# Expert loop rescheduling: weight prefetch order, PSUM banks of the token gather, and the position of the capacity-overflow pass

A Trainium2 kernel in Tile, reviewed for correctness before it was run.

## The reference

~~~python
import math
import jax, jax.numpy as jnp
from jax import lax
import numpy as np
D_MODEL = 2048
BATCH = 1
SEQ = 256
DEPTH = 1
CHUNK = 64
D_MIX = D_MODEL
ATT_HEADS = 8
ATT_HEAD_DIM = 128
D_ATT = ATT_HEADS * ATT_HEAD_DIM
Q_BLOCK = 128
SSD_HEADS = 16
SSD_HEAD_DIM = 64
D_SSD = SSD_HEADS * SSD_HEAD_DIM
SSD_GROUPS = 4
SSD_STATE = 128
CONV_WIDTH = 4
D_CONV = D_SSD + 2 * SSD_GROUPS * SSD_STATE
IN_SPLITS = (D_ATT, 2 * D_ATT, 3 * D_ATT, 3 * D_ATT + ATT_HEADS,
             3 * D_ATT + ATT_HEADS + D_SSD,
             3 * D_ATT + ATT_HEADS + D_SSD + D_CONV)
D_IN_PROJ = 3 * D_ATT + ATT_HEADS + D_SSD + D_CONV + SSD_HEADS
N_EXPERTS = 16
N_EXPERT_GROUPS = 4
EXPERTS_PER_GROUP = N_EXPERTS // N_EXPERT_GROUPS
TOP_GROUPS = 1
TOP_K = 2
D_EXPERT = 1024
PLE_DIM = 256
DEEPNORM_ALPHA = (2 * DEPTH) ** 0.25
DEEPNORM_BETA = (8 * DEPTH) ** -0.25
LN_EPS = 1e-5
RMS_EPS = 1e-5
kernel_name = "fox_ssd_hybrid_deepnorm_moe"
def layer_norm(x, g, b):
    xf = x.astype(jnp.float32)
    mu = xf.mean(-1, keepdims=True)
    var = jnp.square(xf - mu).mean(-1, keepdims=True)
    return ((xf - mu) * lax.rsqrt(var + LN_EPS) * g + b).astype(x.dtype)
def forgetting_attention(q, k, v, log_f):
    b, s, h, dh = q.shape
    f_cum = jnp.transpose(jnp.cumsum(log_f, axis=1), (0, 2, 1))
    pos = jnp.arange(s)
    scale = dh ** -0.5
    def block(i):
        start = i * Q_BLOCK
        qb = lax.dynamic_slice_in_dim(q, start, Q_BLOCK, axis=1)
        fq = lax.dynamic_slice_in_dim(f_cum, start, Q_BLOCK, axis=2)
        qpos = start + jnp.arange(Q_BLOCK)
        logits = jnp.einsum('bqhd,bkhd->bhqk', qb, k,
                            preferred_element_type=jnp.float32) * scale
        logits = logits + fq[..., :, None] - f_cum[..., None, :]
        logits = jnp.where(pos[None, :] <= qpos[:, None], logits, -jnp.inf)
        probs = jax.nn.softmax(logits, axis=-1)
        return jnp.einsum('bhqk,bkhd->bqhd', probs.astype(v.dtype), v)
    out = lax.map(block, jnp.arange(s // Q_BLOCK))
    return jnp.moveaxis(out, 0, 1).reshape(b, s, h * dh)
def causal_depthwise_conv(u, w, bias):
    c = u.shape[-1]
    k = w.shape[0]
    out = lax.conv_general_dilated(u, w[:, None, :], window_strides=(1,),
                                   padding=[(k - 1, 0)],
                                   dimension_numbers=('NWC', 'WIO', 'NWC'),
                                   feature_group_count=c)
    return out + bias
def ssd_scan(xh, dt, a, bm, cm):
    f32 = jnp.float32
    b, s, h, p = xh.shape
    g, n = bm.shape[2], bm.shape[3]
    r = h // g
    nc = s // CHUNK
    xc = xh.reshape(b, nc, CHUNK, g, r, p).astype(f32)
    dtc = dt.reshape(b, nc, CHUNK, g, r)
    bc = bm.reshape(b, nc, CHUNK, g, n).astype(f32)
    cc = cm.reshape(b, nc, CHUNK, g, n).astype(f32)
    a_cum = jnp.cumsum(dtc * a.reshape(g, r), axis=2)
    seg = a_cum[:, :, :, None] - a_cum[:, :, None, :]
    causal = jnp.tril(jnp.ones((CHUNK, CHUNK), dtype=bool))[:, :, None, None]
    decay = jnp.exp(jnp.where(causal, seg, -jnp.inf))
    cb = jnp.einsum('bcign,bcjgn->bcijg', cc, bc)
    y_diag = jnp.einsum('bcijg,bcijgr,bcjgr,bcjgrp->bcigrp', cb, decay, dtc, xc)
    decay_to_end = jnp.exp(a_cum[:, :, -1:] - a_cum)
    states = jnp.einsum('bcjgn,bcjgr,bcjgrp->bcgrpn', bc, decay_to_end * dtc, xc)
    chunk_decay = jnp.exp(a_cum[:, :, -1])
    def step(hstate, inp):
        st, dec = inp
        return hstate * dec[..., None, None] + st, hstate
    h0 = jnp.zeros((b, g, r, p, n), f32)
    _, prev = lax.scan(step, h0, (jnp.moveaxis(states, 1, 0),
                                  jnp.moveaxis(chunk_decay, 1, 0)))
    prev = jnp.moveaxis(prev, 0, 1)
    y_off = jnp.einsum('bcign,bcgrpn,bcigr->bcigrp', cc, prev, jnp.exp(a_cum))
    return (y_diag + y_off).reshape(b, s, h, p)
def hybrid_mixer(x, w_in, b_forget, conv_w, conv_b, dt_bias, a_log, d_skip,
                 ssd_norm_w, w_out):
    f32 = jnp.float32
    b, s, _ = x.shape
    proj = jnp.einsum('bsd,de->bse', x, w_in)
    q, k, v, f_logit, z, xbc, dt_raw = jnp.split(proj, IN_SPLITS, axis=-1)
    qh = q.reshape(b, s, ATT_HEADS, ATT_HEAD_DIM)
    kh = k.reshape(b, s, ATT_HEADS, ATT_HEAD_DIM)
    vh = v.reshape(b, s, ATT_HEADS, ATT_HEAD_DIM)
    log_f = jax.nn.log_sigmoid((f_logit + b_forget).astype(f32))
    att = forgetting_attention(qh, kh, vh, log_f)
    xbc = jax.nn.silu(causal_depthwise_conv(xbc, conv_w, conv_b))
    xs, bm, cm = jnp.split(xbc, (D_SSD, D_SSD + SSD_GROUPS * SSD_STATE), axis=-1)
    dt = jax.nn.softplus((dt_raw + dt_bias).astype(f32))
    a = -jnp.exp(a_log.astype(f32))
    xh = xs.reshape(b, s, SSD_HEADS, SSD_HEAD_DIM)
    y = ssd_scan(xh, dt, a,
                 bm.reshape(b, s, SSD_GROUPS, SSD_STATE),
                 cm.reshape(b, s, SSD_GROUPS, SSD_STATE))
    y = y + d_skip.astype(f32)[:, None] * xh.astype(f32)
    yg = (y.reshape(b, s, D_SSD) * jax.nn.silu(z.astype(f32))).reshape(b, s, SSD_GROUPS, -1)
    yg = yg * lax.rsqrt(jnp.mean(jnp.square(yg), -1, keepdims=True) + RMS_EPS)
    ssd = (yg.reshape(b, s, D_SSD) * ssd_norm_w).astype(x.dtype)
    mixed = jnp.concatenate([att.astype(x.dtype), ssd], axis=-1)
    return jnp.einsum('bse,ed->bsd', mixed, w_out)
def routed_experts(x, w_router, router_bias, w_gate, w_up, w_down):
    f32 = jnp.float32
    b, s, d = x.shape
    xt = x.reshape(b * s, d)
    scores = jax.nn.sigmoid(jnp.einsum('td,de->te', xt, w_router,
                                       preferred_element_type=f32))
    biased = (scores + router_bias.astype(f32)).reshape(-1, N_EXPERT_GROUPS, EXPERTS_PER_GROUP)
    group_score = lax.top_k(biased, 2)[0].sum(-1)
    _, top_group = lax.top_k(group_score, TOP_GROUPS)
    group_mask = (top_group[:, :, None] == jnp.arange(N_EXPERT_GROUPS)).any(axis=1)
    masked = jnp.where(group_mask[:, :, None], biased, -jnp.inf).reshape(-1, N_EXPERTS)
    _, top_idx = lax.top_k(masked, TOP_K)
    top_w = jnp.take_along_axis(scores, top_idx, axis=-1)
    top_w = top_w / top_w.sum(-1, keepdims=True)
    combine = jnp.einsum('tk,tke->te', top_w, jax.nn.one_hot(top_idx, N_EXPERTS, dtype=f32))
    out = jnp.zeros((b * s, d), f32)
    for e in range(N_EXPERTS):
        hid = jax.nn.silu(xt @ w_gate[e]) * (xt @ w_up[e])
        out = out + combine[:, e:e + 1] * (hid @ w_down[e])
    return out.reshape(b, s, d).astype(x.dtype)
def per_layer_embedding(x, p_i, w_ple, w_ple_gate):
    gate = jax.nn.sigmoid(jnp.einsum('bsd,de->bse', x, w_ple_gate))
    return gate * jnp.einsum('bsk,kd->bsd', p_i, w_ple)
def setup_inputs(seed: int = 0) -> dict:
    key = jax.random.key(seed)
    ks = jax.random.split(key, 24)
    f32 = jnp.float32
    nrm = lambda k, shape: jax.random.normal(k, shape, f32)
    x = nrm(ks[0], (BATCH, SEQ, D_MODEL))
    p = nrm(ks[1], (DEPTH, BATCH, SEQ, PLE_DIM))
    col_scale = jnp.concatenate([
        jnp.ones((2 * D_ATT,), f32),
        jnp.full((D_ATT,), DEEPNORM_BETA, f32),
        jnp.ones((D_IN_PROJ - 3 * D_ATT,), f32)])
    w_in = nrm(ks[2], (DEPTH, D_MODEL, D_IN_PROJ)) * D_MODEL ** -0.5 * col_scale
    b_forget = jax.random.uniform(ks[3], (DEPTH, ATT_HEADS), f32, 1.0, 5.0)
    conv_w = nrm(ks[4], (DEPTH, CONV_WIDTH, D_CONV)) * CONV_WIDTH ** -0.5
    conv_b = 0.02 * nrm(ks[5], (DEPTH, D_CONV))
    dt0 = jnp.exp(jax.random.uniform(ks[6], (DEPTH, SSD_HEADS), f32,
                                     math.log(1e-3), math.log(1e-1)))
    dt_bias = dt0 + jnp.log(-jnp.expm1(-dt0))
    a_log = jnp.log(jax.random.uniform(ks[7], (DEPTH, SSD_HEADS), f32, 1.0, 16.0))
    d_skip = 1.0 + 0.1 * nrm(ks[8], (DEPTH, SSD_HEADS))
    ssd_norm_w = 1.0 + 0.1 * nrm(ks[9], (DEPTH, D_SSD))
    w_out = nrm(ks[10], (DEPTH, D_MIX, D_MODEL)) * D_MIX ** -0.5 * DEEPNORM_BETA
    ln1_g = 1.0 + 0.05 * nrm(ks[11], (DEPTH, D_MODEL))
    ln1_b = 0.02 * nrm(ks[12], (DEPTH, D_MODEL))
    w_router = nrm(ks[13], (D_MODEL, N_EXPERTS)) * D_MODEL ** -0.5
    router_bias = 0.01 * nrm(ks[14], (N_EXPERTS,))
    w_gate = nrm(ks[15], (DEPTH, N_EXPERTS, D_MODEL, D_EXPERT)) * D_MODEL ** -0.5
    w_up = nrm(ks[16], (DEPTH, N_EXPERTS, D_MODEL, D_EXPERT)) * D_MODEL ** -0.5 * DEEPNORM_BETA
    w_down = nrm(ks[17], (DEPTH, N_EXPERTS, D_EXPERT, D_MODEL)) * D_EXPERT ** -0.5 * DEEPNORM_BETA
    w_ple = nrm(ks[18], (DEPTH, PLE_DIM, D_MODEL)) * PLE_DIM ** -0.5
    w_ple_gate = nrm(ks[19], (DEPTH, D_MODEL, D_MODEL)) * D_MODEL ** -0.5
    ln2_g = 1.0 + 0.05 * nrm(ks[20], (DEPTH, D_MODEL))
    ln2_b = 0.02 * nrm(ks[21], (DEPTH, D_MODEL))
    return {"x": x, "p": p, "w_in": w_in, "b_forget": b_forget,
            "conv_w": conv_w, "conv_b": conv_b, "dt_bias": dt_bias,
            "a_log": a_log, "d_skip": d_skip, "ssd_norm_w": ssd_norm_w,
            "w_out": w_out, "ln1_g": ln1_g, "ln1_b": ln1_b,
            "w_router": w_router, "router_bias": router_bias,
            "w_gate": w_gate, "w_up": w_up, "w_down": w_down,
            "w_ple": w_ple, "w_ple_gate": w_ple_gate,
            "ln2_g": ln2_g, "ln2_b": ln2_b}
def reference(x, p, w_in, b_forget, conv_w, conv_b, dt_bias, a_log, d_skip,
              ssd_norm_w, w_out, ln1_g, ln1_b, w_router, router_bias,
              w_gate, w_up, w_down, w_ple, w_ple_gate, ln2_g, ln2_b):
    h = x
    for i in range(DEPTH):
        mix = hybrid_mixer(h, w_in[i], b_forget[i], conv_w[i], conv_b[i],
                           dt_bias[i], a_log[i], d_skip[i], ssd_norm_w[i], w_out[i])
        h = layer_norm(DEEPNORM_ALPHA * h + mix, ln1_g[i], ln1_b[i])
        moe = routed_experts(h, w_router, router_bias, w_gate[i], w_up[i], w_down[i])
        ple = per_layer_embedding(h, p[i], w_ple[i], w_ple_gate[i])
        h = layer_norm(DEEPNORM_ALPHA * h + moe + ple, ln2_g[i], ln2_b[i])
    return h
_drawn_inputs = setup_inputs
def setup_inputs(seed=0):
    import zlib
    import numpy as np
    out = dict(_drawn_inputs(seed))
    spreads = {}
    factors = {'conv_b': 3.918, 'ln2_b': 2.772}
    for name, (base, spread) in spreads.items():
        noise = np.random.default_rng([zlib.crc32(name.encode()), seed]).standard_normal(out[name].shape)
        drawn = base * np.exp(spread * noise) if base else spread * noise
        out[name] = __import__('jax').numpy.asarray(drawn.astype(out[name].dtype))
    for name, factor in factors.items():
        out[name] = (out[name] * factor).astype(out[name].dtype)
    return out
~~~

## The kernel before

This version passed the check below.

Parts that the change does not touch are left out, as marked.

~~~python
from contextlib import ExitStack, contextmanager
import concourse.bass as bass
import concourse.tile as tile
from concourse import mybir
from concourse._compat import with_exitstack
F32 = mybir.dt.float32
F32R = mybir.dt.float32r
AF = mybir.ActivationFunctionType
OP = mybir.AluOpType
AX = mybir.AxisListType
PSUM = bass.MemoryType.PSUM
S, DM, NT = 256, 2048, 2
KB = DM // 128
NH, HD = 8, 128
SH, SP, SG = 16, 64, 4
NE, FE, CAP = 16, 1024, 64
C_F, C_Z, C_XBC, C_DT = 3072, 3080, 4104, 6152
ALPHA = 2.0 ** 0.25
BIG = 3.0e38
TAIL_POOL = (0, 2, 4)
WB = 3
RING0, RING1, RING2, RING3 = 4, 2, 2, 4
R = 4
PLE_AT = (3, 6, 9, 12)
RES_AT = (2, 4, 5, 7)
LN2_AT = 13
PLE_PARTS = ((0, 4), (4, 12), (12, 16))
OV_AT = 7
def bcast(src, offset, pattern, parts=128):
    return bass.AP(tensor=src.tensor, offset=src.offset + offset, ap=[[0, parts]] + pattern)
class Front:
    pass
class Ring:
    def __init__(self):
        self.loads, self.n, self.pools, self.spare, self.tiles = [], 0, [], [], {}
        self.once = None
    def add(self, pool, bufs):
        self.pools.append((pool, bufs))
        self.spare += [len(self.pools) - 1] * bufs
    def tile(self, j):
        pool, bufs = self.pools[j]
        return pool.tile([128, 4096], F32, name=f"ring{j}", tag=f"ring{j}", bufs=bufs)
    def fill(self, n=100):
        while self.spare and n and self.n < len(self.loads):
            j = self.spare.pop(0)
            key, load = self.loads[self.n]
            self.n += 1
            n -= 1
            t = self.tile(j)
            load(t)
            self.tiles[key] = (t, j)
    def take(self, key):
        t, j = self.tiles.pop(key)
        if j != self.once:
            self.spare.append(j)
        return t
def plan_loads(nc, ring, i):
    def rows(src, row0, nrow, col0, ncol):
        return lambda t: nc.sync.dma_start(
            t[:, :nrow // 128 * ncol].rearrange("p (k f) -> p k f", f=ncol),
            src[row0:row0 + nrow, col0:col0 + ncol].rearrange("(k p) f -> p k f", p=128))
    def wide(src, b, r):
        return lambda t: nc.sync.dma_start(t, src[b * 128 * r:(b + 1) * 128 * r, :].rearrange("(p r) f -> p (r f)", r=r))
    def gate_part(g, c):
        cs = slice(c * 512, (c + 1) * 512)
        k0, k1 = PLE_PARTS[g]
        def load(t):
            v = t.rearrange("p (k f) -> p k f", f=512)
            for k in range(k0, k1, R):
                nc.sync.dma_start(v[:, k - k0:k - k0 + R, :],
                                  i["w_ple_gate"][0][k * 128:(k + R) * 128, cs].rearrange("(p r) f -> p r f", r=R))
            if k1 == KB:
                nc.sync.dma_start(v[:, k1 - k0:k1 - k0 + 2, :], i["w_ple"][0][:, cs].rearrange("(k p) f -> p k f", p=128))
        return load
    def quarter(src, q):
        def load(t):
            v = t.rearrange("p (k d f) -> p k d f", d=2, f=256)
            for b in range(4):
                for dh in range(2):
                    nc.sync.dma_start(
                        v[:, 2 * b:2 * b + 2, dh, :],
                        src[b * 256:(b + 1) * 256, dh * 1024 + q * 256:dh * 1024 + (q + 1) * 256]
                        .rearrange("(p r) f -> p r f", r=2))
        return load
    L = ring.loads
    L.append(("p", rows(i["p"][0, 0], 0, 256, 0, 256)))
    for e in range(NE):
        if e in PLE_AT:
            c = PLE_AT.index(e)
            L += [(("pg", c, g), gate_part(g, c)) for g in range(3)]
        for k in range(4):
            L.append((("g", e, k), wide(i["w_gate"][0, e], k, R)))
            L.append((("u", e, k), wide(i["w_up"][0, e], k, R)))
        if e < NE - 1:
            L += [(("d", e, k), wide(i["w_down"][0, e], k, 2)) for k in range(4)]
        else:
            L += [(("d", e, q), quarter(i["w_down"][0, e], q)) for q in range(4)]
def front(ctx, tc, i, dbg=lambda *a: None):
    nc = tc.nc
    const = ctx.enter_context(tc.tile_pool(name="const", bufs=1))
    ring = Ring()
    fr0 = ExitStack()
    ring0 = fr0.enter_context(tc.tile_pool(name="ring0", bufs=1))
    dram = ctx.enter_context(tc.tile_pool(name="dram", bufs=1, space=bass.MemoryType.DRAM))
    fr = Front()
    fr.const, fr.ring, fr.dram = const, ring, dram
    plan_loads(nc, ring, i)
    es_mix, es_xt, es_tm, es_ps = (ExitStack() for _ in range(4))
    mixp = es_mix.enter_context(tc.tile_pool(name="mixp", bufs=1))
    xtp = es_xt.enter_context(tc.tile_pool(name="xtp", bufs=1, side="right"))
    psum = es_ps.enter_context(tc.tile_pool(name="psum", bufs=1, space=PSUM))
    tmp_x = es_tm.enter_context(tc.tile_pool(name="tm", bufs=1))
    ident = const.tile([128, 128], F32, name="ident")
    ones = const.tile([128, 128], F32, name="ones")
    nc.gpsimd.memset(ones, 1.0)
    nc.gpsimd.affine_select(ident, ones, pattern=[[-1, 128]], compare_op=OP.is_equal, fill=0.0,
                            base=0, channel_multiplier=1)
    fr.ident, fr.ones = ident, ones
    x = i["x"]
    win = i["w_in"]
    bias24 = mixp.tile([128, 24], F32, name="bias24")
    nc.gpsimd.dma_start(bias24[:, :8], bcast(i["b_forget"], 0, [[1, 8]]))
    nc.gpsimd.dma_start(bias24[:, 8:], bcast(i["dt_bias"], 0, [[1, 16]]))
    nega = mixp.tile([128, SH], F32, name="nega")
    nc.gpsimd.dma_start(nega, bcast(i["a_log"], 0, [[1, 16]]))
    dskip = mixp.tile([128, SH], F32, name="dskip")
    nc.gpsimd.dma_start(dskip, bcast(i["d_skip"], 0, [[1, 16]]))
    cw = mixp.tile([88, 128], F32, name="cw")
    nc.gpsimd.dma_start(cw[0:64], i["conv_w"][0].rearrange("r (b f) -> (r b) f", f=128))
    nc.gpsimd.dma_start(cw[64:80], i["conv_b"][0].rearrange("(b f) -> b f", f=128))
    nc.gpsimd.dma_start(cw[80:88], i["ssd_norm_w"][0].rearrange("(b f) -> b f", f=128))
    lnT = const.tile([128, 2, KB], F32, name="lnT")
    for j, n in enumerate(("ln1_g", "ln1_b")):
        nc.gpsimd.dma_start(lnT[:, j, :].rearrange("p (b r) -> p b r", r=R),
                            i[n][0].rearrange("(b p r) -> p b r", p=128, r=R))
    fr.lnT = lnT
    fr.wr = const.tile([128, KB, 32], F32, name="wr")
    nc.gpsimd.memset(fr.wr, 0.0)
    for r in range(R):
        nc.gpsimd.dma_start(fr.wr.rearrange("p (b r) e -> p r b e", r=R)[:, r, :, :NE],
                            i["w_router"].rearrange("(b p r) e -> p r b e", p=128, r=R)[:, r])
    fr.rb = const.tile([128, NE], F32, name="rb")
    nc.gpsimd.dma_start(fr.rb, bcast(i["router_bias"], 0, [[1, NE]]))
    xq = [tmp_x.tile([128, 4, 128], F32, name="xq", tag="tm", bufs=6) for _ in range(8)]
    xh = [xtp.tile([128, 4, 256], F32R, name=f"xh{c}") for c in range(4)]
    xl = [xtp.tile([128, 4, 256], F32R, name=f"xl{c}") for c in range(4)]
    def x_quarter(c):
        for t in range(NT):
            nc.sync.dma_start(xq[2 * c + t], x[0, t * 128:(t + 1) * 128, c * 512:(c + 1) * 512]
                              .rearrange("p (k f) -> p k f", f=128))
            ps = psum.tile([128, 4, 128], F32, name="pst", tag="tp", bufs=4)
            for k in range(4):
                nc.tensor.transpose(ps[:, k, :], xq[2 * c + t][:, k, :], ident)
            hs = xh[c][:, :, t * 128:(t + 1) * 128]
            nc.scalar.activation(hs, ps, AF.Copy)
            nc.vector.tensor_tensor(xl[c][:, :, t * 128:(t + 1) * 128], ps, hs.bitcast(F32), op=OP.subtract)
    def load_w(src, row0, nrow, col0, ncol, behind=False):
        t = ring0.tile([128, 2048], F32, name="ring0", tag="ring0", bufs=RING0)
        v = t[:, :nrow // 128 * ncol].rearrange("p (k f) -> p k f", f=ncol)
        dma = nc.sync.dma_start(v, src[row0:row0 + nrow, col0:col0 + ncol].rearrange("(k p) f -> p k f", p=128))
        if behind:
            with tc.issue_after(dma.ins):
                ring.fill(1)
        return v
    def split_w(v, nk, ncol):
        n = nk * ncol
        wh = mixp.tile([128, 1024], F32R, name="wh", tag="wh", bufs=WB)
        wl = mixp.tile([128, 1024], F32R, name="wl", tag="wl", bufs=WB)
        h = wh[:, :n].rearrange("p (k f) -> p k f", f=ncol)
        l = wl[:, :n].rearrange("p (k f) -> p k f", f=ncol)
        nc.scalar.activation(h, v, AF.Copy)
        nc.vector.tensor_tensor(l, v, h.bitcast(F32), op=OP.subtract)
        return h, l
    def mm3(ps, ah, al, bh, bl, first, last):
        nc.tensor.matmul(ps, ah, bh, start=first, stop=False)
        nc.tensor.matmul(ps, ah, bl, start=False, stop=False)
        nc.tensor.matmul(ps, al, bh, start=False, stop=last)
    def xT(k, t):
        c, r = divmod(k, 4)
        sl = slice(t * 128, (t + 1) * 128)
        return xh[c][:, r, sl], xl[c][:, r, sl]
    def proj(col0, first=False):
        ps = [psum.tile([128, 512], F32, name="pj", tag="pj", bufs=4) for _ in range(NT)]
        for g in range(4):
            if first:
                x_quarter(g)
            w = load_w(win[0], g * 512, 512, col0, 512)
            for s in range(2):
                bh, bl = split_w(w[:, 2 * s:2 * s + 2, :], 2, 512)
                for r in range(2):
                    k = 4 * g + 2 * s + r
                    for t in range(NT):
                        ah, al = xT(k, t)
                        mm3(ps[t], ah, al, bh[:, r, :], bl[:, r, :], k == 0, k == KB - 1)
        return ps
    def tm_copy(ps, name, func=AF.Copy):
        o = tmp_x.tile([128, NT, 512], F32, name=name, tag="tm", bufs=6)
        for t in range(NT):
            nc.scalar.activation(o[:, t, :], ps[t], func)
        return o
    zs = [tm_copy(proj(C_Z, first=True), "zs", AF.Silu), None]
    xb3 = tm_copy(proj(C_XBC + 1536), "xb")
    NF = 24
    wf = tmp_x.tile([128, KB * NF + 104], F32, name="wf", tag="tm", bufs=6)
# ... lines 205 to 208 left out
    wf2 = tmp_x.tile([128, 2, KB * NF + 104], F32R, name="wf2", tag="tm", bufs=6)
    nc.scalar.activation(wf2[:, 0, :], wf, AF.Copy)
    nc.vector.tensor_tensor(wf2[:, 1, :], wf, wf2[:, 0, :].bitcast(F32), op=OP.subtract)
    pfT = psum.tile([128, 256], F32, name="pfT", tag="tp", bufs=4)
# ... lines 213 to 218 left out
    fdT = mixp.tile([NF, 256], F32, name="fdT", tag="lar")
    nc.vector.tensor_copy(fdT, pfT[:NF, :])
    psf = psum.tile([128, NT, NF], F32, name="psf", tag="tp", bufs=4)
# ... lines 222 to 224 left out
    sd = es_sd.enter_context(tc.tile_pool(name="sd", bufs=1))
    def small(name):
        return mixp.tile([128, NT, 24], F32, name=name)
# ... lines 228 to 248 left out
    psr = psum.tile([24, NT, 128], F32, name="psr", tag="tp", bufs=4)
    for t in range(NT):
        nc.tensor.transpose(psr[:, t, :], la[:, t, :], ident)
    rows = mixp.tile([24, 4, 128], F32, name="rows")
    lar = mixp.tile([24, NT, 128], F32, name="lar", tag="lar")
    on2 = mixp.tile([24, 256], F32, name="on2")
# ... lines 255 to 260 left out
    scr = dram.tile([24, 4, 128], F32, name="scr")
    nc.scalar.dma_start(scr, rows)
    psc = psum.tile([128, 4, 24], F32, name="psc", tag="tp", bufs=4)
    for b in range(4):
        nc.tensor.transpose(psc[:, b, :], rows[:, b, :], ident[:24, :24])
    cols = mixp.tile([128, 4, 24], F32, name="cols")
    nc.vector.tensor_copy(cols, psc)
    pcw = psum.tile([128, 88], F32, name="pcw", tag="tp", bufs=4)
    nc.tensor.transpose(pcw, cw, ident[:88, :88])
    cwT = mixp.tile([128, 88], F32, name="cwT")
# ... lines 271 to 273 left out
    xdt = [sd.tile([128, 1024], F32, name=f"xdt{t}") for t in range(NT)]
    xsd = [sd.tile([128, 1024], F32, name=f"xsd{t}") for t in range(NT)]
    bct = [sd.tile([128, 256], F32, name=f"bct{b}") for b in range(8)]
    def conv_block(xb, r, b, dst):
        ps = psum.tile([128, 256], F32, name="pcv", tag="tp", bufs=4)
# ... lines 279 to 285 left out
    for c in (3, 2, 0, 1):
        xb = xb3 if c == 3 else tm_copy(proj(C_XBC + c * 512), "xb")
        if c < 2:
            xs = [sd.tile([128, 256], F32, name="xs", tag="xs", bufs=4) for _ in range(4)]
        for r in range(4):
            conv_block(xb, r, 4 * c + r, xs[r] if c < 2 else bct[4 * (c - 2) + r])
        if c < 2:
            for t in range(NT):
                ps = psum.tile([128, 512], F32, name="pxt", tag="tp", bufs=4)
# ... lines 295 to 304 left out
    vst = mixp.tile([128, NT, SG], F32, name="vst")
    half = mixp.tile([128, NT, SG], F32, name="half")
    nc.gpsimd.memset(half, -0.5)
    for g in range(SG):
        pcb = psum.tile([128, 3, 128], F32, name="pcb", tag="tp", bufs=4)
        BT, CT = bct[g], bct[4 + g]
        nc.tensor.matmul(pcb[:, 0:2, :].rearrange("p a b -> p (a b)"), BT[:, :128], CT, start=True, stop=True)
        nc.tensor.matmul(pcb[:, 2, :], BT[:, 128:], CT[:, 128:], start=True, stop=True)
        cbm = sd.tile([128, 3, 128], F32, name="cbm", tag="cbm", bufs=2)
# ... lines 314 to 316 left out
        rowD = sd.tile([128, 4, 2, 128], F32, name="rowD", tag="rowD", bufs=2)
        base = (8 + 4 * g) * 512
        nc.gpsimd.dma_start(rowD, bcast(scr, base, [[512, 4], [256, 2], [1, 128]]))
        py = [psum.tile([128, 256], F32, name="py", tag="tp", bufs=4) for _ in range(NT)]
        for hh in range(4):
            h = 4 * g + hh
            seg = sd.tile([128, 3, 128], F32, name="seg", tag="seg", bufs=2)
# ... lines 324 to 328 left out
            M = sd.tile([128, 3, 128], F32, name="M", tag="M", bufs=2)
# ... lines 330 to 336 left out
        for t in range(NT):
# ... lines 338 to 340 left out
            sq = sd.tile([128, 256], F32, name="sq", tag="sq", bufs=1)
# ... lines 342 to 349 left out
    moh = [mixp.tile([128, 256], F32R, name=f"moh{b}") for b in range(KB)]
    mol = [mixp.tile([128, 256], F32R, name=f"mol{b}") for b in range(KB)]
    for b in range(8):
        ps = psum.tile([128, 256], F32, name="pmo", tag="tp", bufs=4)
# ... lines 354 to 360 left out
    at = es_at.enter_context(tc.tile_pool(name="at", bufs=1))
    scale = HD ** -0.5
    for hg in range(2):
        qkv = [tm_copy(proj(j * 1024 + hg * 512), "qkv") for j in range(3)]
        if hg == 1:
            es_xt.close()
            ring.add(ctx.enter_context(tc.tile_pool(name="ring1", bufs=1, side="right")), RING1)
        rowF = at.tile([128, 4, 256], F32, name="rowF", tag="rowF", bufs=1)
        nc.gpsimd.dma_start(rowF, bcast(scr, 4 * hg * 512, [[512, 4], [1, 256]]))
        for hh in range(4):
            h = 4 * hg + hh
            hs = slice(hh * 128, (hh + 1) * 128)
            RF = at.tile([128, 3, 128], F32, name="RF", tag="RF", bufs=2)
# ... lines 374 to 378 left out
            pq = psum.tile([128, 2, 256], F32, name="pq", tag="tp", bufs=4)
# ... lines 380 to 382 left out
            qk = at.tile([128, 2, 256], F32, name="qk", tag="qk", bufs=2)
            nc.scalar.activation(qk, pq, AF.Copy)
            pl = psum.tile([128, 3, 128], F32, name="pl", tag="tp", bufs=4)
            nc.tensor.matmul(pl[:, 0, :], qk[:, 0, :128], qk[:, 1, :128], start=True, stop=True)
            nc.tensor.matmul(pl[:, 1:3, :].rearrange("p a b -> p (a b)"), qk[:, 0, 128:], qk[:, 1, :],
                             start=True, stop=True)
            L = at.tile([128, 3, 128], F32, name="L", tag="L", bufs=2)
            nc.vector.scalar_tensor_tensor(L, pl, scale, RF, op0=OP.mult, op1=OP.subtract)
            mx = at.tile([128, 2], F32, name="mx", tag="mx", bufs=2)
            sm = at.tile([128, 2], F32, name="sm", tag="sm", bufs=2)
# ... lines 393 to 399 left out
            pt = psum.tile([128, 3, 128], F32, name="pt", tag="tp", bufs=4)
            for b in range(3):
                nc.tensor.transpose(pt[:, b, :], L[:, b, :], ident)
            PT = at.tile([128, 3, 128], F32, name="PT", tag="PT", bufs=2)
            nc.vector.tensor_copy(PT, pt)
            po = psum.tile([128, 256], F32, name="po", tag="tp", bufs=4)
# ... lines 406 to 414 left out
    hp = ctx.enter_context(tc.tile_pool(name="hp", bufs=1, side="right"))
    h = hp.tile([128, NT, DM], F32, name="h")
    pT = hp.tile([128, 2, 256], F32, name="pT")
    ring.add(ctx.enter_context(tc.tile_pool(name="ring2", bufs=1, side="right")), RING2)
    es_xr = ExitStack()
    xr = es_xr.enter_context(tc.tile_pool(name="xr", bufs=1, side="right")).tile([128, NT, DM], F32, name="xr")
# ... lines 421 to 423 left out
    st = const.tile([128, NT, 8, 6], F32, name="bnst")
# ... lines 425 to 443 left out
    def out_psum():
        return [psum.tile([128, 512], F32, name="pj", tag="pj", bufs=4) for _ in range(NT)]
# ... lines 446 to 451 left out
    pp = psum.tile([128, 2, 256], F32, name="pp", tag="tp", bufs=4)
# ... lines 453 to 467 left out
def back(ctx, tc, i, out, fr, dbg=lambda *a: None):
    nc = tc.nc
    const, ring, h, pT, ident, lnT, st = fr.const, fr.ring, fr.h, fr.pT, fr.ident, fr.lnT, fr.st
    mp = ctx.enter_context(tc.tile_pool(name="mp", bufs=1))
    psum = ctx.enter_context(tc.tile_pool(name="psum2", bufs=1, space=PSUM))
    ring.add(ctx.enter_context(tc.tile_pool(name="ring3", bufs=1)), RING3)
# ... lines 474 to 476 left out
    def sm(name, n):
        return const.tile([128, NT, n], F32, name=name)
    def pl_psum():
        return psum.tile([128, 512], F32, name="pl", tag="pl", bufs=2)
    def mt_psum(shape):
        return psum.tile(shape, F32, name="mt", tag="mt", bufs=2)
    mv = const.tile([128, NT, 2], F32, name="mv")
    mhalf = const.tile([128, NT], F32, name="mhalf")
    nc.gpsimd.memset(mhalf, -0.5)
    rstd = const.tile([128, NT], F32, name="rstd")
# ... lines 487 to 491 left out
    hT = mp.tile([128, KB, 256], F32, name="hT")
    ln2 = hT.rearrange("p (j k) t -> p j (k t)", j=2)
    stats(5)
    nmr = const.tile([128, NT], F32, name="nmr")
    nc.vector.scalar_tensor_tensor(nmr, mv[:, :, 0], -1.0, rstd, op0=OP.mult, op1=OP.mult)
    warm = const.tile([128, NT], F32, name="warm")
# ... lines 498 to 500 left out
            r, v = fr.xr[:, t, c * 512:(c + 1) * 512], h[:, t, c * 512:(c + 1) * 512].rearrange("p (r f) -> p f r", r=R)
            r = r.rearrange("p (f r) -> p f r", r=R)
            if t and c < 3:
                nc.scalar.activation(v, r, AF.Identity, bias=nmr[:, t:t + 1], scale=rstd[:, t:t + 1])
            else:
                nc.vector.tensor_scalar(v, r, mv[:, t, 0:1], rstd[:, t:t + 1], op0=OP.subtract, op1=OP.mult)
    fr.es_xr.close()
    es_bonus = ExitStack()
    ring.add(es_bonus.enter_context(tc.tile_pool(name="bonus", bufs=1, side="right")), 1)
    ring.once = len(ring.pools) - 1
    ring.fill()
    ybank = psum.tile([128, 2, 512], F32, name="py", tag="y", bufs=1)
    banks = [psum.tile([128, 512], F32, name="bk", tag=tag, bufs=2) for tag in ("gu", "gu", "mt", "mt")]
    banks = banks[:2] + [ybank[:, 0, :], ybank[:, 1, :]] + banks[2:]
    banks += [psum.tile([128, 512], F32, name="bk", tag="gu", bufs=2) for _ in range(2)]
    for k2 in range(8):
        ps = banks[k2].rearrange("p (k t) -> p k t", k=2)
        for r in range(2):
            k = 2 * k2 + r
            for t in range(NT):
                nc.tensor.transpose(ps[:, r, t * 128:(t + 1) * 128], h[:, t, k * 128:(k + 1) * 128], ident)
        for r in range(2):
            k = 2 * k2 + r
            if r:
                nc.scalar.activation(hT[:, k, :], ps[:, r, :], AF.Identity, bias=lnT[:, 1, k:k + 1],
                                     scale=lnT[:, 0, k:k + 1])
            else:
                nc.vector.tensor_scalar(hT[:, k, :], ps[:, r, :], lnT[:, 0, k:k + 1], lnT[:, 1, k:k + 1],
                                        op0=OP.mult, op1=OP.add)
    sel4 = const.tile([128, NE], F32, name="sel4")
    nc.vector.tensor_reduce(sel4, ident.rearrange("p (g e) -> p e g", e=32)[:, :NE, :], axis=AX.X, op=OP.add)
    pr4 = mt_psum([128, 256])
    for k in range(KB):
        g = k % 4
        nc.tensor.matmul(pr4[32 * g:32 * g + 32], fr.wr[:, k, :], hT[:, k, :], start=k < 4, stop=k >= KB - 4)
    r4 = mp.tile([128, 256], F32, name="r4", tag="cm", bufs=2)
    nc.scalar.activation(r4, pr4, AF.Copy)
    pr = mt_psum([128, NT, NE])
    for t in range(NT):
        nc.tensor.matmul(pr[:, t, :], r4[:, t * 128:(t + 1) * 128], sel4, start=True, stop=True)
    rb = fr.rb
    sc, bi, ps6, gs, gm, gq = sm("sc", NE), sm("bi", NE), const.tile([128, NT, 4, 6], F32, name="ps6"), \
        sm("gs", 4), sm("gm", 1), sm("gq", 4)
    i1 = const.tile([128, CAP], F32, name="i1")
    nc.gpsimd.iota(i1, pattern=[[1, CAP]], base=1, channel_multiplier=0, allow_small_or_imprecise_dtypes=True)
    wt = const.tile([128, NE], F32, name="wt")
    nc.gpsimd.iota(wt, pattern=[[-1, NE]], base=NE, channel_multiplier=0, allow_small_or_imprecise_dtypes=True)
    nc.scalar.activation(sc, pr, AF.Sigmoid)
    nc.vector.tensor_tensor(bi, sc, rb[:, None, :].to_broadcast([128, NT, NE]), op=OP.add)
    b4 = bi.rearrange("p t (g e) -> p (t g) e", e=4)
    p6 = ps6.rearrange("p t g n -> p (t g) n")
    nc.vector.tensor_tensor(p6[:, :, 0:3], b4[:, :, 0:3], b4[:, :, 1:4], op=OP.add)
    nc.vector.tensor_tensor(p6[:, :, 3:5], b4[:, :, 0:2], b4[:, :, 2:4], op=OP.add)
    nc.vector.tensor_tensor(p6[:, :, 5:6], b4[:, :, 0:1], b4[:, :, 3:4], op=OP.add)
    nc.vector.tensor_reduce(gs, ps6, axis=AX.X, op=OP.max)
    def first_max(dst, src, n, scratch):
        b = [128, NT, n]
        nc.vector.tensor_reduce(gm, src, axis=AX.X, op=OP.max)
        nc.vector.tensor_tensor(scratch, src, gm.to_broadcast(b), op=OP.is_equal)
        nc.vector.tensor_tensor(scratch, scratch, wt[:, None, :n].to_broadcast(b), op=OP.mult)
        nc.vector.tensor_reduce(gm, scratch, axis=AX.X, op=OP.max)
        nc.vector.tensor_tensor(dst, scratch, gm.to_broadcast(b), op=OP.is_equal)
    s1, s2, cw, tmp = sm("s1", NE), sm("s2", NE), sm("cw", NE), sm("tmp", NE)
    first_max(gq, gs, 4, gs)
    nc.vector.tensor_scalar(gq, gq, -1.0, BIG, op0=OP.add, op1=OP.mult)
    g8 = gq.rearrange("p t g -> p (t g)")
    nc.vector.tensor_tensor(b4, b4, g8[:, :, None].to_broadcast([128, 8, 4]), op=OP.add)
    first_max(s1, bi, NE, tmp)
    nc.vector.scalar_tensor_tensor(bi, s1, -BIG, bi, op0=OP.mult, op1=OP.add)
    first_max(s2, bi, NE, tmp)
    nc.vector.tensor_tensor(s1, s1, s2, op=OP.add)
    tri = const.tile([128, 128], F32, name="tri")
    nc.gpsimd.affine_select(tri, fr.ones, pattern=[[1, 128]], compare_op=OP.is_gt, fill=0.0,
                            base=0, channel_multiplier=-1)
    pp = mt_psum([128, NT, NE])
    nc.tensor.matmul(pp[:, 0, :], tri, s1[:, 0, :], start=True, stop=True)
    nc.tensor.matmul(pp[:, 1, :], fr.ones, s1[:, 0, :], start=True, stop=False)
    nc.tensor.matmul(pp[:, 1, :], tri, s1[:, 1, :], start=False, stop=True)
    pos = sm("pos", NE)
    nc.vector.scalar_tensor_tensor(pos, pp, 1.0, s1, op0=OP.add, op1=OP.mult)
    nc.vector.tensor_tensor(cw, sc, s1, op=OP.mult)
    nc.vector.tensor_reduce(gm, cw, axis=AX.X, op=OP.add)
    nc.vector.reciprocal(gm, gm)
    nc.vector.tensor_tensor(cw, cw, gm.to_broadcast([128, NT, NE]), op=OP.mult)
    dbg("cw", cw)
    dbg("pos", pos)
    place = [None]
    @contextmanager
    def phase():
        after = tc.issue_after(place[0]) if place[0] else ExitStack()
        with after:
            yield
        place[0] = [i for i in nc.cur_bb.bb.instructions if i.engine == mybir.EngineType.PE][-1]
    H2 = ((0, slice(0, 64)), (1, slice(64, 128)))
    def onehot(e):
        b = e // 2 % 2
        oh = fr.wr.rearrange("p (b t j k) e -> p b t j (k e)", b=2, t=2, j=2)[:, b]
        for t in range(NT):
            for j in range(2):
                nc.vector.tensor_scalar(oh[:, t, j], i1, pos[:, t, e + j:e + j + 1], None, op0=OP.is_equal)
        return oh
    def gather(oh):
        xg = mp.tile([128, KB, 2, CAP], F32, name="xg", tag="xg")
        for k4 in range(4):
            ps = mt_psum([128, 4, 2, CAP])
            ks = range(4 * k4, 4 * k4 + 4)
            for k in ks:
                cols = slice(k * 128, (k + 1) * 128)
                for t in range(NT):
                    nc.tensor.matmul(ps[:, k % 4], h[:, t, cols], oh[:, t], start=t == 0, stop=t == 1)
            if k4 % 2:
                for k in ks:
                    nc.scalar.activation(xg[:, k], ps[:, k % 4], AF.Identity, bias=lnT[:, 1, k:k + 1],
                                         scale=lnT[:, 0, k:k + 1])
            else:
                b = [128, 4, 2 * CAP]
                v, p = (a.rearrange("p k e c -> p k (e c)") for a in (xg[:, ks.start:ks.stop], ps))
                gain, bias = (lnT[:, n, ks.start:ks.stop, None].to_broadcast(b) for n in range(2))
                nc.vector.tensor_tensor(v, p, gain, op=OP.mult)
                nc.vector.tensor_tensor(v, v, bias, op=OP.add)
        return xg
    def gate_up(e, xg):
        pgu = [psum.tile([128, 512], F32, name="pgu", tag="gu", bufs=2) for _ in range(2)]
        for b in range(4):
            for j in range(2):
                w = v2(ring.take(("gu"[j], e, b)), FE)
                for r in range(R):
                    k = R * b + r
                    for fh, hs in H2:
                        nc.tensor.matmul(pgu[j][hs], xg[:, k, e % 2, :], w[:, r, fh * 512:(fh + 1) * 512],
                                         start=k == 0, stop=k == KB - 1)
            ring.fill()
        return pgu
    def hidden(e, pgu, oh, between):
        hid = mp.tile([128, 512], F32, name="hid", tag="w2", bufs=1)
        nc.scalar.activation(hid, pgu[0], AF.Sigmoid)
        nc.vector.tensor_tensor(hid, hid, pgu[0], op=OP.mult)
        nc.vector.tensor_tensor(hid, hid, pgu[1], op=OP.mult)
        with phase():
            between(0)
        hid_parts = phase()
        hid_parts.__enter__()
        ps2 = psum.tile([128, 2, 512], F32, name="py", tag="y", bufs=1)
        ps, pc = ps2[:, 0, :].rearrange("p (j t) -> p j t", t=128), ps2[:, 1, :256]
        for t in range(NT):
            for _, hs in H2:
                nc.tensor.matmul(pc[hs, t * 128:(t + 1) * 128], oh[:, t, e % 2, :], ident, start=True, stop=True)
        for j in range(4):
            nc.tensor.transpose(ps[:, j, :], hid[:, j // 2 * 256 + j % 2:(j // 2 + 1) * 256:2], ident)
        hidT = mp.tile([128, 4, 128], F32, name="hidT")
        nc.scalar.activation(hidT, ps, AF.Copy)
        cm = mp.tile([128, 256], F32R, name="cm", tag="cm", bufs=2)
        nc.scalar.activation(cm, pc, AF.Copy)
        hid_parts.__exit__(None, None, None)
        with phase():
            between(1)
        return hidT, cm
    def give_back(e, cm, y, cols, n, pss):
        for t in range(NT):
            ps = pss(t)
            for j in range(2):
                for dh, hs in H2:
                    nc.tensor.matmul(ps[dh], cm[hs, t * 128:(t + 1) * 128], y[cols // 512][j][hs, cols % 512:cols % 512 + n],
                                     start=j == 0, stop=j == 1)
            for dh, hs in H2:
                a = acc[:, t, dh * 1024 + cols:dh * 1024 + cols + n]
                if e:
                    nc.vector.scalar_tensor_tensor(a, ps[dh], cw[:, t, e:e + 1], a, op0=OP.mult, op1=OP.add)
                else:
                    nc.vector.tensor_scalar(a, ps[dh], cw[:, t, e:e + 1], None, op0=OP.mult)
    def y_parts():
        y = mp.tile([128, 2, 2, 512], F32R, name="y0", tag="y")
        return [(y[:, c, 0, :], y[:, c, 1, :]) for c in range(2)]
    def split_y(y, ps, col, n):
        yh, yl = (part[:, col % 512:col % 512 + n] for part in y[col // 512])
        nc.scalar.activation(yh, ps, AF.Copy)
        nc.vector.tensor_tensor(yl, ps, yh.bitcast(F32), op=OP.subtract)
    def down(e, hidT):
        py = psum.tile([128, 2, 512], F32, name="py", tag="y", bufs=1)
        for b in range(4):
            w = v2(ring.take(("d", e, b)), DM)
            for r in range(2):
                fb = 2 * b + r
                fh, j = divmod(fb, 4)
                for c in range(2):
                    for dh, hs in H2:
                        nc.tensor.matmul(py[hs, c, :], hidT[:, j, fh * 64:(fh + 1) * 64],
                                         w[:, r, dh * 1024 + c * 512:dh * 1024 + (c + 1) * 512],
                                         start=fb == 0, stop=fb == 7)
            ring.fill()
        y = y_parts()
        for c in range(2):
            split_y(y, py[:, c, :], c * 512, 512)
        return y
    def return_half(e, cm, y, c):
        def pss(t):
            tag = (("mt", "pl"), ("gu", "mt"))[c][t]
            return [psum.tile([128, 512], F32, name="bk", tag=tag, bufs=2) for _ in range(2)]
        give_back(e, cm, y, c * 512, 512, pss)
    def down_last(e, hidT, cm):
        py = psum.tile([128, 2, 512], F32, name="py", tag="y", bufs=1)
        y = y_parts()
        for q in range(4):
            pq = py[:, q // 2, (q % 2) * 256:(q % 2) * 256 + 256]
            w = ring.take(("d", e, q)).rearrange("p (k d f) -> p k d f", d=2, f=256)
            for fb in range(8):
                fh, j = divmod(fb, 4)
                for dh, hs in H2:
                    nc.tensor.matmul(pq[hs], hidT[:, j, fh * 64:(fh + 1) * 64], w[:, fb, dh, :],
                                     start=fb == 0, stop=fb == 7)
            split_y(y, pq, q * 256, 256)
            def pss(t):
                return [psum.tile([128, 512], F32, name="bk", tag=("gu", "pl")[t], bufs=2)[:, :256] for _ in range(2)]
# ... lines 714 to 718 left out
    def ple_gate(c):
        cs = slice(c * 512, (c + 1) * 512)
        pg = [pl_psum() for _ in range(NT)]
        for g, (k0, k1) in enumerate(PLE_PARTS):
            w = v2(ring.take(("pg", c, g)), 512)
            for k in range(k0, k1):
                for t in range(NT):
                    nc.tensor.matmul(pg[t], hT[:, k, t * 128:(t + 1) * 128], w[:, k - k0, :],
                                     start=k == 0, stop=k == KB - 1)
            if k1 < KB:
                ring.fill()
        w = w[:, k1 - k0:k1 - k0 + 2, :]
        for t in range(NT):
            sg = mp.tile([128, 512], F32, name="sg", tag="w2", bufs=1)
            nc.scalar.activation(sg, pg[t], AF.Sigmoid)
            ps = mt_psum([128, 512])
            for k in range(2):
                nc.tensor.matmul(ps, pT[:, k, t * 128:(t + 1) * 128], w[:, k, :], start=k == 0, stop=k == 1)
# ... lines 737 to 739 left out
    def overflow():
# ... lines 741 to 746 left out
        with tc.If(n_over > 0):
            with tc.For_i(0, NE, 1) as e:
                ovc = mp.tile([128, NT], F32, name="ovc")
                nc.sync.dma_start(ovc, scro[bass.ds(e, 1)].rearrange("o t p -> p (o t)"))
                oT = mp.tile([128, 2, 4, 256], F32, name="oT", tag="xg")
                hd = mp.tile([128, 512], F32, name="hd", tag="w2", bufs=1)
                ow2 = mp.tile([128, 2, 512], F32, name="ow", tag="y")
                ow = ow2[:, 0, :], ow2[:, 1, :]
                for fh in range(2):
                    pgs = [psum.tile([128, 512], F32, name="pgu", tag="gu", bufs=2) for _ in range(NT)]
# ... lines 757 to 763 left out
                    for t in range(NT):
                        nc.scalar.activation(hd, pgs[t], AF.Sigmoid)
                        nc.vector.tensor_tensor(hd, hd, pgs[t], op=OP.mult)
                        nc.vector.tensor_tensor(hd, hd, pus[t], op=OP.mult)
                        ps = mt_psum([128, 4, 128])
                        for j in range(4):
                            nc.tensor.transpose(ps[:, j, :], hd[:, j * 128:(j + 1) * 128], ident)
                        nc.scalar.activation(oT[:, fh, :, t * 128:(t + 1) * 128], ps, AF.Copy)
                for c in range(4):
                    cs = slice(c * 512, (c + 1) * 512)
                    pys = psum.tile([128, 2, 512], F32, name="py", tag="y", bufs=1)
# ... lines 775 to 799 left out
    for e in range(NE):
# ... lines 801 to 804 left out
        if e == 1:
            es_bonus.close()
            acc = ctx.enter_context(tc.tile_pool(name="accp", bufs=1, side="right")).tile([128, NT, DM], F32, name="acc")
        hidT, cm = hidden(e, pgu, oh, lambda c: last and return_half(*last, c))
        if e in RES_AT:
            with phase():
                residual(RES_AT.index(e))
        if e == OV_AT:
            overflow()
            place[0] = None
# ... lines 815 to 828 left out
        if e == 0:
            ov, ovw = sm("ov", NE), sm("ovw", NE)
            nc.vector.tensor_scalar(ov, pos, float(CAP), None, op0=OP.is_gt)
            nc.vector.tensor_tensor(ovw, ov, cw, op=OP.mult)
            ovs = const.tile([128, 1], F32, name="ovs")
            nc.vector.tensor_reduce(ovs, ov.rearrange("p t e -> p (t e)"), axis=AX.X, op=OP.add)
            pf = mt_psum([1, 1])
            nc.tensor.matmul(pf, ovs, fr.ones[:, 0:1], start=True, stop=True)
            flag = const.tile([1, 1], mybir.dt.int32, name="flag")
            nc.vector.tensor_copy(flag, pf)
            scro = fr.dram.tile([NE, NT, 128], F32, name="scro")
            po = mt_psum([NE, NT, 128])
            for t in range(NT):
                nc.tensor.transpose(po[:, t, :], ovw[:, t, :], ident)
            ovT = mp.tile([NE, NT, 128], F32, name="ovT", tag="w2", bufs=1)
            nc.vector.tensor_copy(ovT, po)
            nc.gpsimd.dma_start(scro, ovT)
        if e in PLE_AT:
            with phase():
                ple_gate(PLE_AT.index(e))
        if e == LN2_AT:
            for j in range(2):
# ... lines 851 to 871 left out
_INS = ["x", "p", "w_in", "b_forget", "conv_w", "conv_b", "dt_bias", "a_log", "d_skip", "ssd_norm_w", "w_out",
        "ln1_g", "ln1_b", "w_router", "router_bias", "w_gate", "w_up", "w_down", "w_ple", "w_ple_gate",
        "ln2_g", "ln2_b"]
def kernel(**inputs):
# ... lines 876 to 880 left out
    for name in _INS:
        a = _np.ascontiguousarray(inputs[name])
        arrays[f"in_{name}"] = a
        aps[name] = nc.dram_tensor(f"in_{name}", a.shape, mybir.dt.from_np(a.dtype), kind="ExternalInput").ap()
    out = nc.dram_tensor("out_y", (1, S, DM), F32, kind="ExternalOutput").ap()
# ... lines 886 to 890 left out
~~~

## The change

The change makes the ring load the per-layer-embedding gate weights after the expert weights of the same trip, so that prefetch order follows the order of use and gate tiles do not hold ring slots through a whole expert. It spreads the four PSUM tiles of each gather over the `pl` and `mt` tags, so that four banks can be in flight instead of two. It also moves the conditional overflow pass one expert earlier, from trip 7 to trip 6. The arithmetic is meant to stay the same.

~~~diff
--- before.py
+++ after.py
@@ -24,9 +24,9 @@
 PLE_AT = (3, 6, 9, 12)
 RES_AT = (2, 4, 5, 7)
 LN2_AT = 13
 PLE_PARTS = ((0, 4), (4, 12), (12, 16))
-OV_AT = 7
+OV_AT = 6
 def bcast(src, offset, pattern, parts=128):
     return bass.AP(tensor=src.tensor, offset=src.offset + offset, ap=[[0, parts]] + pattern)
 class Front:
     pass
@@ -84,18 +84,18 @@
         return load
     L = ring.loads
     L.append(("p", rows(i["p"][0, 0], 0, 256, 0, 256)))
     for e in range(NE):
-        if e in PLE_AT:
-            c = PLE_AT.index(e)
-            L += [(("pg", c, g), gate_part(g, c)) for g in range(3)]
         for k in range(4):
             L.append((("g", e, k), wide(i["w_gate"][0, e], k, R)))
             L.append((("u", e, k), wide(i["w_up"][0, e], k, R)))
         if e < NE - 1:
             L += [(("d", e, k), wide(i["w_down"][0, e], k, 2)) for k in range(4)]
         else:
             L += [(("d", e, q), quarter(i["w_down"][0, e], q)) for q in range(4)]
+        if e in PLE_AT:
+            c = PLE_AT.index(e)
+            L += [(("pg", c, g), gate_part(g, c)) for g in range(3)]
 def front(ctx, tc, i, dbg=lambda *a: None):
     nc = tc.nc
     const = ctx.enter_context(tc.tile_pool(name="const", bufs=1))
     ring = Ring()
@@ -601,9 +601,9 @@
         return oh
     def gather(oh):
         xg = mp.tile([128, KB, 2, CAP], F32, name="xg", tag="xg")
         for k4 in range(4):
-            ps = mt_psum([128, 4, 2, CAP])
+            ps = psum.tile([128, 4, 2, CAP], F32, name="mt", tag=("pl", "mt")[k4 // 2], bufs=2)
             ks = range(4 * k4, 4 * k4 + 4)
             for k in ks:
                 cols = slice(k * 128, (k + 1) * 128)
                 for t in range(NT):
~~~

## The check

The check is the build for the chip, then a run in the instruction-level simulator with its race detector on. The run must end, and the outputs must be finite and agree with the reference within bounds. The ways it can end:

A. it passes
B. a data race: two accesses to the same memory (SBUF, PSUM or DRAM) that nothing orders, a PSUM bank conflict among them
C. a semaphore race: a wait that different increments can meet, or an increment or clear that is not ordered with a wait and can change what the wait sees
D. deadlock or hang: instructions wait on each other for ever, whether the build finds the cycle, the simulator stops, or the run times out
E. NaN or inf turns up in an output or on the way
F. wrong values: finite, but they differ from the reference by more than the check allows
G. a read of memory that was never written or still holds another tile's data, or an access out of bounds
H. the build refuses the kernel: no space, an operand or instruction that the hardware rules do not allow, or a check of the builder such as low-precision accumulation
I. the chip stops the program with an error

## The review, before the run

**Overflow position and the `xg` slot (least trust).** `mp` is opened with `bufs=1`, and `gather` allocates `xg = mp.tile([128, KB, 2, CAP], F32, name="xg", tag="xg")` with no `bufs` of its own. The tag therefore has one slot.

Inside the conditional, `overflow` allocates `oT = mp.tile([128, 2, 4, 256], F32, name="oT", tag="xg")`, which needs that same slot.

One gather serves two experts. `onehot(e)` builds columns from `pos[:, t, e + j:e + j + 1]` for `j` in 0 and 1, and `gate_up` reads `xg[:, k, e % 2, :]`. The tile for the pair (6, 7) is therefore read by `gate_up(6)` and again by `gate_up(7)`.

- With `OV_AT = 7`, overflow follows `hidden(7)`. Both readers of `xg` are already in the code, so the slot can be released and `oT` can take it.
- With `OV_AT = 6`, overflow follows `hidden(6)`. The half `xg[:, k, 1, :]` is still needed in trip 7. The first write of `oT`, `nc.scalar.activation(oT[:, fh, :, ...], ps, AF.Copy)`, waits for the release of `xg`. That release waits for the matmuls of `gate_up(7)`, which stand after the conditional.

Those matmuls cannot be moved ahead of the block to break the cycle. A conditional is scheduled as a unit, and `place[0] = None` after `overflow()` shows that the code after it starts a new basic block. `gate_up(7)` also cannot precede `hidden(6)`: its two `gu` tiles need the two slots that `hidden(6)` still reads as `pgu`.

The omitted loop lines could gather at the top of trip 6 or prefetch at the end of trip 5. In both cases the tile is live across this point. The block is built whatever `n_over` is, so having no overflowing tokens does not help.

**Other tags used by overflow at trip 6.**
- `w2`: `hid` was last read by the transposes in `hidden(6)`. Safe.
- `y` in SBUF: the `y` of expert 5 is consumed by the two `return_half` calls inside `hidden(6)`. Safe.
- PSUM `gu`, `mt` and `y`: all their readers come earlier in the code. Safe.
- `acc` exists from trip 1 and is first written by the `e == 0` return inside `hidden(1)`. The overflow terms are additive, so order changes only rounding.
- `scro`, `cw` and `flag` are prepared by the end of trip 0. Safe.

**Ring order.** There are 2 + 2 + 4 = 8 lasting slots plus the one-time bonus slot. The `ple_gate` call stands late in the trip, apparently after the down projection, so g/u, d, pg is the order of use. Even if pg were used before d, after `gate_up` the eight slots hold 4 d tiles, 3 pg tiles and one more. No `ring.take` misses its key. The last gate part skips `ring.fill()` while `w` is still used for `w_ple`, and its slot is refilled only later. Safe.

**Gather PSUM.** Banks are `gu` 2 + `mt` 2 + `pl` 2 + `y` 2 = 8, which is unchanged. A `[128, 4, 2, 64]` fp32 tile is 2 KiB, one bank, the same as a `[128, 512]` `pl` tile. `(“pl”, “mt”)[k4 // 2]` gives two tiles per tag. Each is evacuated in the same `k4` pass, and no `pl` tile from `ple_gate` or `return_half` stays open across a gather. Each `k` runs `start` at t = 0 and accumulates at t = 1 before the next `k` starts. The bank-wide clearing of written bits in the Trainium skill, "PSUM — Partial Sum Buffer", therefore cuts no open group.

**Races, semaphores, numerics.** No manual semaphores are added. The `phase()` edges always run from earlier to later code. Data, dtypes and indices are unchanged.

The prefetch and bank changes hold up. The earlier overflow pass asks for a slot whose owner has a reader behind that pass, and the build should report this as a slot deadlock.

A: 7%, B: 1%, C: 1%, D: 86%, E: 0%, F: 1%, G: 2%, H: 2%, I: 0%

Forecast: D.

## The result

The version deadlocked.

~~~text
DeadlockException: Deadlock detected!
Tile oT_5188 (needed by I-5173, BassTileConditionalBlock from kernel.py::747) is waiting for a slot of tag 'xg' of pool 'mp' (bufs=1); all of that tag's slots are held by xg_4938.
Tile ring1_5544 (needed by I-5545, InstDMACopy from kernel.py::63) is waiting for a slot of tag 'ring1' (without tag= or offset=, a tile's tag is its name) of pool 'ring2' (bufs=2); all of that tag's slots are held by ring1_5051, ring1_5115.
Tile ring0_5554 (needed by I-5555, InstDMACopy from kernel.py::63) is waiting for a slot of tag 'ring0' (without tag= or offset=, a tile's tag is its name) of pool 'ring1' (bufs=2); all of that tag's slots are held by ring0_5053, ring0_5112.
Tile ring2_5564 (needed by I-5565, InstDMACopy from kernel.py::63) is waiting for a slot of tag 'ring2' (without tag= or offset=, a tile's tag is its name) of pool 'ring3' (bufs=4); all of that tag's slots are held by ring2_5071, ring2_5073, ring2_5091, ring2_5093.
If the tiles on a line above must be live at the same time, raise bufs= for their tag or give some of them another tag.
  line 886, in kernel: with tile.TileContext(nc) as tc:
~~~

## The repair

A later version passed the same check. Against the failing version:

~~~diff
--- before.py
+++ after.py
@@ -15,23 +15,23 @@
 SH, SP, SG = 16, 64, 4
 NE, FE, CAP = 16, 1024, 64
 C_F, C_Z, C_XBC, C_DT = 3072, 3080, 4104, 6152
 ALPHA = 2.0 ** 0.25
 BIG = 3.0e38
 TAIL_POOL = (0, 2, 4)
 WB = 3
 RING0, RING1, RING2, RING3 = 4, 2, 2, 4
 R = 4
-PLE_AT = (3, 6, 9, 12)
+PLE_AT = (3, 7, 10, 12)
 RES_AT = (2, 4, 5, 7)
 LN2_AT = 13
 PLE_PARTS = ((0, 4), (4, 12), (12, 16))
-OV_AT = 6
+OV_AT = 7
 def bcast(src, offset, pattern, parts=128):
     return bass.AP(tensor=src.tensor, offset=src.offset + offset, ap=[[0, parts]] + pattern)
 class Front:
     pass
 class Ring:
     def __init__(self):
         self.loads, self.n, self.pools, self.spare, self.tiles = [], 0, [], [], {}
         self.once = None
     def add(self, pool, bufs):
~~~

## Which parts matter

Each of these was run through the same check:

- only the part of the repair at lines 24 to 24 (from `PLE_AT = (3, 6, 9, 12)`) of the failing version: deadlocked, as before
- only the part of the repair at lines 28 to 28 (from `OV_AT = 6`) of the failing version: passed the check

## Why

The fault is `OV_AT = 6`. It puts the conditional overflow pass between the two users of one gathered tile.

A gather serves two experts. `onehot` builds columns for `e + j` with `j` in 0 and 1, and `gate_up` reads `xg[:, k, e % 2, :]`. The tile for the pair (6, 7) is read by `gate_up(6)` and again by `gate_up(7)`. Its tag `xg` lives in pool `mp`, opened with `bufs=1`, so it has one slot. `oT` in `overflow` carries `tag="xg"` and needs that same slot.

The tool's numbers can be counted, because tiles and instructions share one counter (tile 5544, its DMA 5545).
- Each step of `gate_up` has 16 matmuls. The fills at 5051/5053, 5071/5073, 5091/5093 and 5112/5115 lie at that spacing.
- They match four `w_down` loads, three gate parts and one load of expert 7. The second and third gate parts take two DMAs each, which accounts for the wider gaps. So this is `gate_up(6)`, and 5033 and 5034 are its two `pgu` tiles.
- A gather that starts at 4938 takes 48 further numbers, and a whole `down` takes 46. Together they end at 5032. So xg_4938 fits the gather for (6, 7), placed before `down(5)`.

Code order is therefore: the gather into xg_4938, `gate_up(6)`, `hidden(6)`, the conditional block with oT_5188, `down(6)`, `gate_up(7)`.

The block waits for the slot of xg_4938. That slot is freed only after the matmuls of `gate_up(7)`. Those write `pgu` tiles of tag `gu`, and the block's `pgs` tiles use tag `gu` earlier in the code. Tiles of one tag are first written in code order, so `gate_up(7)` cannot go ahead of the block. Each side waits for the other. The block is built whatever `n_over` turns out to be, so the data play no part.

The three ring lines follow from this. At 5544, 5554 and 5564 the waiters stand ten numbers apart, which is one step of `down`: eight matmuls, one tile, one DMA. They refill slots in `down(6)`. All eight lasting slots are held by tiles loaded earlier, before the block, whose readers are in `down(6)`, `ple_gate(1)` or `gate_up(7)`, all after it. `down(6)` is itself held back, because its `py` uses tag `y` and the block's `pys` comes first.

The runs of parts decide the repair. `OV_AT = 7` alone passes. At trip 7 both readers of the (6, 7) tile precede the block. The gather for (8, 9) must come after it, since the only place left for it is the omitted lines following `overflow()`. The slot is then released before `oT` asks for it. This removes the cycle and does not merely quiet the check.

`PLE_AT = (3, 7, 10, 12)` alone still deadlocks and `OV_AT = 7` alone passes, so the new `PLE_AT` is neither enough nor needed to remove the fault. The new load order and the gather's `pl`/`mt` banks are untouched by the repair, and the version with `OV_AT = 7` alone passes with both in place.

A separate tag for `oT` should also break this cycle at trip 6. It needs 8 KiB more per partition (2 × 4 × 256 × 4 bytes), and whether that fits is not shown (not run). The evidence also does not show whether the passing runs ever took the overflow branch.

## On a chip

The build stops, so no program reaches a chip. The conflict is still more than a checker's objection: if `oT` were put in that slot anyway, an overflow would overwrite the half of `xg` that `gate_up(7)` reads. This rests on the code; no chip run is shown.

## The review in hindsight

The review was right in cause and letter. The deciding step was to follow the one-slot tag `xg` to both of its users and notice that `xg[:, k, e % 2, :]` keeps the tile alive through the odd trip: "The half `xg[:, k, 1, :]` is still needed in trip 7."

Its ring count also matches the message. It gave 4 d tiles, 3 pg tiles and one more in eight slots, and cleared that part of the change.

One link was weaker than the rest. To show that `gate_up(7)` cannot go before the block, it said that `place[0] = None` "shows that the code after it starts a new basic block". That line clears the instruction used by `issue_after` and does not by itself prove anything about blocks. A unit that cannot be interleaved could still have other work moved wholly ahead of it.

The printed code closes the gap. `pgs` inside the block and `pgu` in `gate_up` share tag `gu` with two slots, so the later `pgu` must wait its turn. The review used this kind of argument for `hidden(6)` but did not extend it to the block's own tiles.

## What to carry to other kernels

When a pass moves to another loop trip, list every tag it borrows and find the last reader of the current holder in the new position. A tile that serves several trips is free only after the last of them, so a move by one trip can be legal at one parity and a deadlock at the other. To prove that the late reader cannot slip ahead, look for a second tag that both pieces share, since tiles of one tag are first written in code order. In a deadlock message with several lines, look for the one whose wait the others follow from: here the ring lines were consequences, and a repair of `OV_AT` alone cleared them.
